# A change to a kernel

A Trainium2 kernel in raw Bass. Each change is traced through the code before it is run; then its result is given, and at the end why.

## The inputs

From the reference program:

~~~python
D_MODEL = 1024
BATCH = 1
SEQ = 2048
DEPTH = 1
N_META = 16
GDN_HEADS = 4
GDN_DK = 128
GDN_DV = 128
GDN_CONV = 4
GDN_CHUNK = 64
GDN_QK = GDN_HEADS * GDN_DK
D_GDN = GDN_HEADS * GDN_DV
GDN_CONV_CH = 2 * GDN_QK + D_GDN
SB_HEADS = 8
SB_DH = 64
SB_BLOCK = 128
D_SB = SB_HEADS * SB_DH
D_MIX = D_GDN + D_SB
IN_SPLIT_SIZES = (GDN_QK, GDN_QK, D_GDN, GDN_HEADS, GDN_HEADS, D_GDN, D_SB, D_SB, D_SB)
D_IN = 2 * GDN_QK + 2 * D_GDN + 2 * GDN_HEADS + 3 * D_SB
D_FF = 2816
FFN_CONV = 3
NORM_EPS = 1e-6
kernel_name = "hymba_gdn_stickbreak_convffn_layer"
_drawn_inputs = setup_inputs
def setup_inputs(seed: int = 0) -> dict:
    key = jax.random.key(seed)
    ks = jax.random.split(key, 20)
    f32 = jnp.float32
    nrm = lambda k, shape, s: jax.random.normal(k, shape, f32) * s
    dt = jnp.exp(jax.random.uniform(ks[5], (DEPTH, GDN_HEADS), f32, math.log(1e-3), math.log(1e-1)))
    return {
        "x": nrm(ks[0], (BATCH, SEQ, D_MODEL), 1.0),
        "meta_tokens": nrm(ks[1], (N_META, D_MODEL), 1.0),
        "attn_pre_norm": 1.0 + nrm(ks[2], (DEPTH, D_MODEL), 0.02),
        "w_in": nrm(ks[3], (DEPTH, D_MODEL, D_IN), D_MODEL ** -0.5),
        "gdn_conv_w": nrm(ks[4], (DEPTH, GDN_CONV, GDN_CONV_CH), GDN_CONV ** -0.5),
        "gdn_A_log": jnp.log(jax.random.uniform(ks[6], (DEPTH, GDN_HEADS), f32, 1.0, 16.0)),
        "gdn_dt_bias": dt + jnp.log(-jnp.expm1(-dt)),
        "gdn_norm_w": 1.0 + nrm(ks[7], (DEPTH, GDN_DV), 0.02),
        "sb_norm_w": 1.0 + nrm(ks[8], (DEPTH, SB_HEADS, SB_DH), 0.02),
        "w_out": nrm(ks[9], (DEPTH, D_MIX, D_MODEL), D_MIX ** -0.5),
        "attn_post_norm": 1.0 + nrm(ks[10], (DEPTH, D_MODEL), 0.02),
        "ffn_pre_norm": 1.0 + nrm(ks[11], (DEPTH, D_MODEL), 0.02),
        "w_ffn_up": nrm(ks[12], (DEPTH, D_MODEL, 2 * D_FF), D_MODEL ** -0.5),
        "ffn_conv_w": nrm(ks[13], (DEPTH, FFN_CONV, 2 * D_FF), FFN_CONV ** -0.5),
        "ffn_conv_b": nrm(ks[14], (DEPTH, 2 * D_FF), 0.01),
        "w_ffn_down": nrm(ks[15], (DEPTH, D_FF, D_MODEL), D_FF ** -0.5),
        "ffn_post_norm": 1.0 + nrm(ks[16], (DEPTH, D_MODEL), 0.02),
    }
def setup_inputs(seed=0):
    import zlib
    import numpy as np
    out = dict(_drawn_inputs(seed))
    spreads = {}
    factors = {'gdn_norm_w': 6.625,
     'sb_norm_w': 4.114,
     'attn_post_norm': 3.519,
     'ffn_pre_norm': 3.388,
     'ffn_conv_b': 7.084,
     'ffn_post_norm': 4.95}
    for name, (base, spread) in spreads.items():
        noise = np.random.default_rng([zlib.crc32(name.encode()), seed]).standard_normal(out[name].shape)
        drawn = base * np.exp(spread * noise) if base else spread * noise
        out[name] = __import__('jax').numpy.asarray(drawn.astype(out[name].dtype))
    for name, factor in factors.items():
        out[name] = (out[name] * factor).astype(out[name].dtype)
    return out
~~~

## The kernel

This version passes the check below. Parts that the changes do not touch are left out, as marked.

~~~python
from contextlib import ExitStack
import concourse.bass as bass
from concourse import mybir
F32 = mybir.dt.float32
F32R = mybir.dt.float32r
U32 = mybir.dt.uint32
ALU = mybir.AluOpType
ACT = mybir.ActivationFunctionType
AX_X = mybir.AxisListType.X
P = 128
D = 1024
KT = D // P
SEQ = 2048
N_META = 16
NT = SEQ // P + 1
LP = NT * P
PAD = LP - SEQ - N_META
GH = 4
SBH = 8
DH = 64
# ... lines 21 to 24 left out
BLK = 512
IN_BLOCKS = [(0, P)] + [(P + BLK * b, BLK) for b in range(SEQ // BLK)]
NB = len(IN_BLOCKS)
FF = 2816
FT = FF // P
LEVELS = 7
class Pool:
# ... lines 32 to 37 left out
    def sem(self, name):
        return self.nc.alloc_semaphore(name=f"{self.tag}_{name}")
    def sems(self, name, n):
        return [self.sem(f"{name}{i}") for i in range(n)]
def own_waits(eng, gate, *waits):
    for sem, value in waits:
        eng.wait_ge(sem, value)
    eng.sem_inc(gate, 1)
def norm_and_transpose(nc, h0, pre_w, ident_d, u_hi, u_lo):
    with ExitStack() as ctx:
        m = Pool(nc, ctx, "n")
        SLOTS = 4
# ... lines 50 to 58 left out
        const_in = m.sem("const_in")
        x_in = m.sems("x_in", SLOTS)
        ssq_ok, var_ok, rstd_ok = m.sems("ssq_ok", SLOTS), m.sems("var_ok", SLOTS), m.sems("rstd_ok", SLOTS)
        power_ok, pool_gate, act_gate = m.sem("power_ok"), m.sem("pool_gate"), m.sem("act_gate")
        u_ok, tr_ok, hi_ok, lo_ok = m.sems("u_ok", SLOTS), m.sems("tr_ok", SLOTS), m.sems("hi_ok", SLOTS), m.sems("lo_ok", SLOTS)
# ... lines 64 to 74 left out
        def _(sp):
# ... lines 76 to 82 left out
        def _(pool):
            nc.gpsimd.memset(power[:], -0.5).then_inc(power_ok, 1)
            pool.wait_ge(power_ok, 1)
            def body(t, s, n):
                own_waits(pool, pool_gate, (ssq_ok[s], n + 1), (u_ok[s], n))
                nc.gpsimd.tensor_scalar(var[:, s:s + 1], ssq[:, s:s + 1], 1.0 / D, EPS,
                                        ALU.mult, ALU.add).then_inc(var_ok[s], 1)
                pool.wait_ge(var_ok[s], n + 1)
# ... lines 91 to 94 left out
        def _(act):
            act.wait_ge(power_ok, 1)
            def squares(t, s, n):
                act.wait_ge(x_in[s], (n + 1) * 16)
                act.wait_ge(tr_ok[s], n * 2)
                act.wait_ge(var_ok[s], n)
                nc.scalar.activation(u[:, s], x[:, s], ACT.Square, accum_out=ssq[:, s:s + 1]).then_inc(ssq_ok[s], 1)
            def body(t, s, n):
                for b in range(2):
                    own_waits(act, act_gate, (tr_ok[s], n * 2 + b + 1))
                    nc.scalar.copy(u_hi[:, 4 * b:4 * b + 4, bass.ts(t, P)], tr[s][b][:]).then_inc(hi_ok[s], 1)
            tiles(act, body, squares)
        @block.vector
        def _(dve):
# ... lines 109 to 113 left out
            def body(t, s, n):
                for b in range(2):
                    dve.wait_ge(hi_ok[s], n * 2 + b + 1)
                    hi = u_hi[:, 4 * b:4 * b + 4, bass.ts(t, P)]
                    nc.vector.tensor_tensor(u_lo[:, 4 * b:4 * b + 4, bass.ts(t, P)], tr[s][b][:], hi.bitcast(F32),
                                            ALU.subtract).then_inc(lo_ok[s], 1)
            tiles(dve, body, scale)
        @block.tensor
        def _(pe):
            pe.wait_ge(const_in, 32)
            def body(t, s, n):
                pe.wait_ge(u_ok[s], n + 1)
                for b in range(2):
                    pe.wait_ge(lo_ok[s], n * 2)
# ... lines 128 to 132 left out
def project_in(nc, w_in, conv_w_d, ones_d, exp_bias_d, u_hi, u_lo, proj):
    H = CONV_W - 1
    with ExitStack() as ctx:
        m_ = Pool(nc, ctx, "i")
# ... lines 137 to 147 left out
        const_in, memset_ok = m_.sem("const_in"), m_.sem("memset_ok")
        pool_gate, act_gate = m_.sem("pool_gate"), m_.sem("act_gate")
        w_in_ok, hi_ok, lo_ok = m_.sems("w_in_ok", 2), m_.sems("hi_ok", 2), m_.sems("lo_ok", 2)
        acc_last, stored = m_.sems("acc_last", 2), m_.sems("stored", 2)
        acc_ok, acc_used = m_.sems("acc_ok", NB - 1), m_.sems("acc_used", NB)
        tap_ok = m_.sem("tap_ok")
        conv_ok, silu_ok, sq_ok = m_.sem("conv_ok"), m_.sem("silu_ok"), m_.sem("sq_ok")
        nrm_ok, ln_ok, exp_ok, scaled = m_.sem("nrm_ok"), m_.sem("ln_ok"), m_.sem("exp_ok"), m_.sem("scaled")
# ... lines 156 to 172 left out
        def _(sp):
# ... lines 174 to 176 left out
            def load(m, s, n):
                sp.wait_ge(lo_ok[s], n)
# ... lines 179 to 202 left out
        def _(pool):
# ... lines 204 to 206 left out
            def hi(m, s, n):
                own_waits(pool, pool_gate, (w_in_ok[s], n * 16 + 16), (acc_last[s], n))
                nc.gpsimd.tensor_copy(w_hi[:, s], w_raw[:, s]).then_inc(hi_ok[s], 1)
# ... lines 210 to 214 left out
        def _(pe):
            pe.wait_ge(const_in, 48)
            def main(m, s, n, between=None):
                pe.wait_ge(lo_ok[s], n + 1)
# ... lines 219 to 227 left out
            def sums(m, s, b):
                off, w = IN_BLOCKS[b]
                if b == 0:
                    pe.wait_ge(sq_ok, m + 1)
# ... lines 232 to 242 left out
        def _(act):
# ... lines 244 to 247 left out
            def step(m, s, n, norm_behind):
                if not isinstance(m, int) or m > 1:
                    act.wait_ge(scaled, m - 1 if not isinstance(m, int) or m <= T_V else T_V)
# ... lines 251 to 265 left out
                if norm_behind or isinstance(m, int) and m == 0:
                    act.wait_ge(silu_ok, m + 1)
                    nc.scalar.activation(stage[:, s, H:H + LP], out[:, s], ACT.Square).then_inc(sq_ok, 1)
# ... lines 269 to 284 left out
        def _(dve):
            dve.wait_ge(const_in, 48)
            dve.wait_ge(memset_ok, 2)
            def lo(s, n):
                dve.wait_ge(hi_ok[s], n + 1)
                nc.vector.tensor_tensor(w_lo[:, s], w_raw[:, s], w_hi[:, s].bitcast(F32),
                                        ALU.subtract).then_inc(lo_ok[s], 1)
# ... lines 292 to 312 left out
def delta_net(nc, proj, a_log, dt_bias, norm_w_d, ones_d, ident_d, tri_d, neg_d, mask_l_d, mask_u_d, y_t):
    with ExitStack() as ctx:
        m_ = Pool(nc, ctx, "g")
# ... lines 316 to 343 left out
        const_in, gates = m_.sem("const_in"), m_.sem("gates")
        mem_ok, gate_step, gate_ps = m_.sem("mem_ok"), m_.sem("gate_step"), m_.sem("gate_ps")
        pool_gate, dve_gate = m_.sem("pool_gate"), m_.sem("dve_gate")
# ... lines 347 to 370 left out
        def _(sp):
# ... lines 372 to 384 left out
        def _(pool):
# ... lines 386 to 389 left out
            def body(chunks):
# ... lines 391 to 400 left out
                for c, s, n in chunks:
                    own_waits(pool, pool_gate, (ssq_ok[s], n + 1), (on_ok[s], n))
                    nc.gpsimd.tensor_scalar(var[:, s], ssq[:, s], 1.0 / P, EPS, ALU.mult, ALU.add)\
                      .then_inc(var_ok[s], 1)
                    pool.wait_ge(var_ok[s], n + 1)
# ... lines 406 to 408 left out
        def _(act):
# ... lines 410 to 457 left out
        def _(dve):
# ... lines 459 to 479 left out
            nc.vector.tensor_tensor(soft[:], g_last[:], g_cum[:], ALU.subtract).then_inc(gate_step, 1)
            dve.wait_ge(gates, 1)
            dve.wait_ge(mem_ok, 2)
            def body(chunks):
# ... lines 484 to 489 left out
                for c, s, n in chunks:
                    dve.wait_ge(gb_ok[s], n + 1)
                    dve.wait_ge(decay_ok[s], n)
                    nc.vector.tensor_tensor(expo[:, s], b_x[s][:], at(c, g_cum), ALU.subtract).then_inc(diff_ok[s], 1)
# ... lines 494 to 509 left out
                for c, s, n in chunks:
# ... lines 511 to 518 left out
                    nc.vector.tensor_tensor(o_sq[:, s], o[:, s], o[:, s], ALU.mult).then_inc(sq_ok[s], 1)
                    dve.wait_ge(sq_ok[s], n + 1)
                    dve.wait_ge(var_ok[s], n)
# ... lines 522 to 535 left out
        def _(pe):
# ... lines 537 to 548 left out
            def body(chunks):
# ... lines 550 to 596 left out
                first, second = chunks[0], chunks[1] if len(chunks) > 1 else None
                for lv in range(L):
                    y_product(lv, *first)
# ... lines 600 to 603 left out
                    x_product(lv, *first)
                    u_product(lv, *first)
# ... lines 606 to 636 left out
def stick_breaking(nc, proj, norm_w_d, ident_d, strict_d, y_t):
    GRP = BLK // P
    with ExitStack() as ctx:
        m_ = Pool(nc, ctx, "s")
        q_raw, k_raw, v_raw = m_.sb("q_raw", [P, LP]), m_.sb("k_raw", [P, LP]), m_.sb("v_raw", [DH, LP])
        q_st = m_.sb("q_st", [P, LP], F32R)
        k_hi, k_lo = m_.sb("k_hi", [P, LP], F32R), m_.sb("k_lo", [P, LP], F32R)
        v = m_.sb("v", [P, NT, DH])
        LOOK = 3
        ROWS = LOOK + 2
        c_row, a_row = m_.sb("c_row", [P, ROWS, LP]), m_.sb("a_row", [P, ROWS, LP])
        a_t = m_.sb("a_t", [P, 3, GRP, P])
        o, o_sq = m_.sb("o", [P, NT, DH]), m_.sb("o_sq", [P, NT, DH])
        yt = m_.sb("yt", [DH, LP])
# ... lines 651 to 653 left out
        floor = m_.sb("floor", [P, LP])
        norm_w = m_.sb("norm_w", [P, SBH, DH])
        b_z = [m_.ps(f"b_z{b}", [P, BLK]) for b in range(3)]
        b_t = [m_.ps(f"b_t{b}", [P, GRP, P]) for b in range(3)]
        b_o = [m_.ps(f"b_o{b}", [P, BLK // DH, DH]) for b in range(2)]
        const_in, mem_ok, stored = m_.sem("const_in"), m_.sem("mem_ok"), m_.sem("stored")
        qk_in, v_in = m_.sem("qk_in"), m_.sem("v_in")
        hi_ok, lo_ok, vt_ok = m_.sem("hi_ok"), m_.sem("lo_ok"), m_.sem("vt_ok")
        z_ok, sig_ok, diag_ok = m_.sem("z_ok"), m_.sem("sig_ok"), m_.sem("diag_ok")
        scan_ok, att_ok, t_ok = m_.sem("scan_ok"), m_.sem("att_ok"), m_.sem("t_ok")
        ev_ok = m_.sems("ev_ok", 3)
        av_ok, o_ok = m_.sem("av_ok"), m_.sem("o_ok")
        sq_ok, sum_ok, var_ok, rstd_ok, scaled, y_ok = (m_.sem(n) for n in
                                                        ("sq_ok", "sum_ok", "var_ok", "rstd_ok", "scaled", "y_ok"))
        yt_ps, gates = m_.sem("yt_ps"), m_.sems("gate", 2)
        block = ctx.enter_context(nc.Block())
        groups = [(bq, j, min(GRP, bq + 1 - j * GRP)) for bq in range(NT) for j in range(-(-(bq + 1) // GRP))]
        NG = len(groups)
        first = [next(i for i, g in enumerate(groups) if g[0] == bq) for bq in range(NT)] + [NG]
        V_GROUPS = [(t, min(BLK // DH, NT - t)) for t in range(0, NT, BLK // DH)]
# ... lines 674 to 682 stand in the diff
            return bq % (LOOK + 1) if bq < SHORT else (bq - SHORT) % (LOOK + 2)
        def row_before(bq):
            for back in (0, 1):
                for x in range(bq - 1 if back == 0 else NT - 1, -1, -1):
                    if row_of(x) == row_of(bq):
                        return back, x
        PIECES = [slice(0, BLK), slice(BLK, LP)]
        def plan(fin):
            seq = [("v", i) for i in range(NV)]
            for bq in range(NT):
                if bq + LOOK == NT:
                    seq += [("next split", 0)]
                ts = [("t", i) for i in range(first[bq], first[bq + 1])]
                if fin and bq == FIN_AT:
                    seq += [("y", i) for i in range(NY)]
                if bq + LOOK < NT:
                    zs = [("z", i) for i in range(first[bq + LOOK], first[bq + LOOK + 1])]
                    for k in range(max(len(zs), len(ts))):
                        seq += zs[k:k + 1] + ts[k:k + 1]
                else:
                    row = bq + LOOK - NT
                    seq += ts + [("next z", i) for i in range(first[row], first[row + 1])]
                if bq + LOOK == NT:
                    seq += [("next split", 1)]
            return seq
        BEFORE = [("next split", 0)] + [("next z", i) for i in range(first[LOOK])] + [("next split", 1)]
        TURNS0 = [w for w in plan(False) if w[0] in "vty"]
        TURNS = [w for w in plan(True) if w[0] in "vty"]
        LAST_TURNS = [("y", i) for i in range(NY)]
        def uses(turns, bank):
            return len(range(bank, len(turns), 3))
        def heads(eng, body, finish):
            body(0, TURNS0, [0, 0, 0])
            with eng.Fori(1, SBH) as hd:
                body(hd, TURNS, [(hd - 1) * uses(TURNS, b) + uses(TURNS0, b) for b in range(3)])
            finish(SBH - 1, LAST_TURNS, [(SBH - 1) * uses(TURNS, b) + uses(TURNS0, b) for b in range(3)])
        def turn(turns, base, kind, i):
            j = turns.index((kind, i))
            return j % 3, base[j % 3] + j // 3
        def free_bank(eng, used, hd, i):
            if not isinstance(hd, int) or hd * NG + i >= 3:
# ... lines 724 to 726 left out
        def _(sp):
            for tile, dram in consts:
                sp.dma_start(tile[:], dram).then_inc(const_in, 16)
            rows = proj.rearrange("t p k -> (t p) k")
            def load_part(hd, kind, dst, ready):
                src = rows[bass.ds((T_SB + 4 * kind) * P + hd * DH, DH), :]
                sp.dma_start(dst, src).then_inc(ready, 16)
            def load_qk(hd):
                for kind, dst in ((0, q_raw[0:DH]), (0, q_raw[DH:P]), (1, k_raw[0:DH]), (1, k_raw[DH:P])):
                    load_part(hd, kind, dst, qk_in)
            load_qk(0)
            load_part(0, 2, v_raw[:], v_in)
            with sp.Fori(1, SBH) as hd:
                sp.wait_ge(lo_ok, hd * len(PIECES))
                load_qk(hd)
                sp.wait_ge(vt_ok, hd * NV)
                load_part(hd, 2, v_raw[:], v_in)
            sp.wait_ge(lo_ok, SBH * len(PIECES))
            load_qk(SBH)
        @block.gpsimd
        def _(pool):
            nc.gpsimd.memset(power[:], -0.5).then_inc(mem_ok, 1)
            nc.gpsimd.memset(floor[:, 0:LP - P], 0.0).then_inc(mem_ok, 1)
            pool.wait_ge(const_in, 16 * len(consts))
            nc.gpsimd.tensor_scalar(floor[:, LP - P:LP], strict[:], -1.0, 1.0, ALU.mult, ALU.add).then_inc(mem_ok, 1)
            pool.wait_ge(mem_ok, 3)
            def rstd_of(hd):
                pool.wait_ge(var_ok, hd + 1)
# ... lines 755 to 761 stand in the diff
                    pool.wait_ge(sig_ok, hd * NG + first[bq + 1])
                    nc.gpsimd.tensor_tensor(a_row[:, r, d], a_row[:, r, d], strict[:], ALU.mult).then_inc(diag_ok, 1)
                    pool.wait_ge(diag_ok, hd * NT + bq + 1)
                    pool.wait_ge(scan_ok, hd * NT + bq + 1)
                    for i in range(first[bq], first[bq + 1]):
                        _, j, w = groups[i]
                        lo = j * BLK
# ... lines 769 to 774 stand in the diff
            act.wait_ge(mem_ok, 3)
            def evacuate(hd, turns, base, kind, i):
                b, n = turn(turns, base, kind, i)
                if kind == "y":
                    t, w = Y_GROUPS[i]
# ... lines 780 to 782 left out
                    nc.scalar.copy(yt[:, t * P:(t + w) * P], b_t[b][0:DH, 0:w].rearrange("p g k -> p (g k)"))\
                      .then_inc(ev_ok[b], 1)
                    if i == NY - 1:
                        act.wait_ge(ev_ok[b], n + 1)
                        act.dma_start(y_t[4:8].rearrange("t p k -> (t p) k")[bass.ds(hd * DH, DH), :], yt[:])\
                           .then_inc(stored, 16)
                elif kind == "v":
                    t, w = V_GROUPS[i]
                    act.wait_ge(vt_ok, hd * NV + i + 1)
                    act.wait_ge(av_ok, hd * NG)
                    nc.scalar.copy(v[:, t:t + w], b_t[b][:].rearrange("p g k -> p (g k)")[:, 0:w * DH]
                                   .rearrange("p (t k) -> p t k", k=DH)).then_inc(ev_ok[b], 1)
                else:
                    w = groups[i][2]
# ... lines 797 to 799 left out
            def split(hd, piece):
                cols = PIECES[piece]
                act.wait_ge(qk_in, hd * 64 + 64)
                act.wait_ge(z_ok, hd * NG)
                nc.scalar.copy(q_st[:, cols], q_raw[:, cols])
                nc.scalar.copy(k_hi[:, cols], k_raw[:, cols]).then_inc(hi_ok, 1)
            def sigmoids(hd, i):
                bq, j, w = groups[i]
                r, cols = row_of(bq), slice(j * BLK, j * BLK + w * P)
                act.wait_ge(z_ok, hd * NG + i + 1)
                back, block_before = row_before(bq)
                if j == 0 and not (back and isinstance(hd, int) and hd == 0):
                    act.wait_ge(t_ok, (hd - back) * NG + first[block_before + 1])
                nc.scalar.activation(c_row[:, r, cols], b_z[i % 3][:, 0:w * P], ACT.Sigmoid, scale=-float(DH) ** -0.5)
                nc.scalar.activation(a_row[:, r, cols], b_z[i % 3][:, 0:w * P], ACT.Sigmoid,
                                     scale=float(DH) ** -0.5).then_inc(sig_ok, 1)
            def body(hd, turns, base):
                for kind, i in plan(turns is TURNS):
# ... lines 818 to 821 left out
                    elif kind == "next split":
                        split(hd + 1, i)
                    elif kind == "v" or kind == "y" or on_act(i):
                        evacuate(hd - 1 if kind == "y" else hd, turns, base, kind, i)
                    if kind == "t" and i + 1 == first[groups[i][0] + 1]:
                        for e, bq in enumerate(O_ENDS):
                            if groups[i][0] == min(bq + 1, NT - 1):
                                low, high = 8 * e, min(8 * e + 8, NT)
                                act.wait_ge(av_ok, hd * NG + first[bq + 1])
# ... lines 831 to 833 left out
            for kind, i in BEFORE:
                (split if kind == "next split" else sigmoids)(0, i)
            def finish(hd, turns, base):
                for i in range(NY):
                    evacuate(hd, turns, base, "y", i)
            heads(act, body, finish)
            act.wait_ge(stored, SBH * 16)
        @block.vector
        def _(dve):
            dve.wait_ge(mem_ok, 3)
            def norm(hd):
                dve.wait_ge(o_ok, (hd + 1) * len(O_ENDS))
                nc.vector.tensor_tensor(o_sq[:], o[:], o[:], ALU.mult).then_inc(sq_ok, 1)
                dve.wait_ge(sq_ok, hd + 1)
                nc.vector.reduce_sum(ssq[:], o_sq[:], axis=AX_X).then_inc(sum_ok, 1)
                dve.wait_ge(sum_ok, hd + 1)
                dve.wait_ge(rstd_ok, hd)
                nc.vector.tensor_scalar(var[:], ssq[:], 1.0 / DH, EPS, ALU.mult, ALU.add).then_inc(var_ok, 1)
            def scale(hd):
                dve.wait_ge(rstd_ok, hd + 1)
                dve.wait_ge(yt_ps, hd * NY)
                nc.vector.tensor_tensor(o_sq[:], o[:], rstd[:].unsqueeze(2).to_broadcast([P, NT, DH]),
                                        ALU.mult).then_inc(scaled, 1)
                dve.wait_ge(scaled, hd + 1)
                w = norm_w[:, bass.ds(hd, 1), :].to_broadcast([P, NT, DH])
                nc.vector.tensor_tensor(o_sq[:], o_sq[:], w, ALU.mult).then_inc(y_ok, 1)
            def scan(hd, bq):
                K = (bq + 1) * P
                row = c_row[:, row_of(bq), 0:K][:, ::-1]
                dve.wait_ge(sig_ok, hd * NG + first[bq + 1])
                nc.vector.tensor_tensor_scan(out=row, data0=row, data1=floor[:, LP - K:LP][:, ::-1], initial=1.0,
                                             op0=ALU.mult, op1=ALU.max).then_inc(scan_ok, 1)
            def split(hd, piece):
                cols = PIECES[piece]
                dve.wait_ge(hi_ok, hd * len(PIECES) + piece + 1)
                nc.vector.tensor_tensor(q_st[DH:P, cols], q_raw[DH:P, cols], q_st[DH:P, cols].bitcast(F32),
                                        ALU.subtract)
                nc.vector.tensor_tensor(k_lo[:, cols], k_raw[:, cols], k_hi[:, cols].bitcast(F32),
                                        ALU.subtract).then_inc(lo_ok, 1)
# ... lines 873 to 886 stand in the diff
                            continue
                        b, n = turn(turns, base, "t", i)
                        dve.wait_ge(t_ok, hd * NG + i + 1)
# ... lines 890 to 901 stand in the diff
            heads(dve, body, finish)
        @block.tensor
        def _(pe):
            pe.wait_ge(const_in, 16 * len(consts))
            def y_out(hd, turns, base, i):
                b, n = turn(turns, base, "y", i)
                own_waits(pe, gates[1], (y_ok, hd + 1), (ev_ok[b], n))
                t, w = Y_GROUPS[i]
                for k in range(w):
                    last = nc.tensor.transpose(b_t[b][0:DH, k], o_sq[:, t + k], ident[:])
                last.then_inc(yt_ps, 1)
            def scores(hd, i):
                bq, j, w = groups[i]
                if i == 0 or i == first[GRP]:
                    pe.wait_ge(lo_ok, hd * len(PIECES) + (1 if i == 0 else 2))
                free_bank(pe, sig_ok, hd, i)
                cols = slice(j * BLK, j * BLK + w * P)
                nc.tensor.matmul(b_z[i % 3][:, 0:w * P], q_st[:, bq * P:bq * P + P], k_hi[:, cols],
                                 start=True, stop=False)
                nc.tensor.matmul(b_z[i % 3][:, 0:w * P], q_st[:, bq * P:bq * P + P], k_lo[:, cols],
                                 start=False, stop=True).then_inc(z_ok, 1)
            for kind, i in BEFORE:
                if kind == "next z":
                    scores(0, i)
            def body(hd, turns, base):
                for kind, i in plan(turns is TURNS):
                    if kind == "v":
                        b, n = turn(turns, base, "v", i)
# ... lines 930 to 932 left out
                        for k in range(w):
                            last = nc.tensor.transpose(flat[:, k * DH:(k + 1) * DH],
                                                       v_raw[:, (t + k) * P:(t + k + 1) * P], ident[0:DH, 0:DH])
                        last.then_inc(vt_ok, 1)
# ... lines 937 to 940 left out
                    elif kind == "t":
                        b, n = turn(turns, base, "t", i)
                        bq, j, w = groups[i]
                        pe.wait_ge(att_ok, hd * NG + i + 1)
                        pe.wait_ge(ev_ok[b], n)
                        for k in range(w):
                            c0 = (j * GRP + k) * P
# ... lines 948 to 954 left out
                    elif kind == "y":
                        y_out(hd - 1, turns, base, i)
            pending = []
            def product(hd, bq, j, w, i, b, n):
# ... lines 959 to 961 left out
                for k in range(w):
                    kb = j * GRP + k
# ... lines 964 to 968 left out
def project_out(nc, y_t, w_out, h0, post_w, pre_w, ident_d, h2, u2_hi_d, u2_lo_d):
    with ExitStack() as ctx:
        m_ = Pool(nc, ctx, "o")
        w_raw = m_.sb("w_raw", [P, 2, D])
        w_hi, w_lo = m_.sb("w_hi", [P, KT, D], F32R), m_.sb("w_lo", [P, KT, D], F32R)
        y_raw = m_.sb("y_raw", [P, 2, KT, P])
        y_hi, y_lo = m_.sb("y_hi", [P, 2, KT, P], F32R), m_.sb("y_lo", [P, 2, KT, P], F32R)
        x = m_.sb("x", [P, 2, D])
        mix, h, u, junk = m_.sb("mix", [P, D]), m_.sb("h", [P, 2, D]), m_.sb("u", [P, 2, D]), m_.sb("junk", [P, D])
        t_hi, t_lo = m_.sb("t_hi", [P, 2, KT, P], F32R), m_.sb("t_lo", [P, 2, KT, P], F32R)
# ... lines 979 to 985 left out
        const_in, power_ok, wh_ok, wl_ok = (m_.sem(n) for n in ("const_in", "power_ok", "wh_ok", "wl_ok"))
        w_in = m_.sems("w_in", 2)
        y_in, x_in, hi_ok, lo_ok, acc_ok = (m_.sems(n, 2) for n in ("y_in", "x_in", "hi_ok", "lo_ok", "acc_ok"))
        tr_ok, th_ok, tl_ok, h_st, u_st = (m_.sems(n, 2) for n in ("tr_ok", "th_ok", "tl_ok", "h_st", "u_st"))
        sqa, suma, vara, rstda, sqb, varb, rstdb = (m_.sem(n) for n in
                                                    ("sqa", "suma", "vara", "rstda", "sqb", "varb", "rstdb"))
        mix_ok, h_ok, u_ok = m_.sem("mix_ok"), m_.sem("h_ok"), m_.sem("u_ok")
        pool_gate, sp_gate = m_.sem("pool_gate"), m_.sem("sp_gate")
        block = ctx.enter_context(nc.Block())
        def walk(eng, step, last):
            step(0, 0, 0, True, False)
            step(1, 1, 0, True, False)
            with eng.Fori(1, NT // 2) as i:
# ... lines 999 to 1004 left out
        def _(sp):
# ... lines 1006 to 1008 left out
            def load(t, s, n):
                sp.wait_ge(lo_ok[s], n)
# ... lines 1011 to 1014 left out
            for k in range(KT):
# ... lines 1016 to 1018 left out
            def step(t, s, n, more, behind):
                if more:
                    load(t + 1, 1 - s, n + s)
                if behind:
# ... lines 1023 to 1035 left out
        def _(pool):
            nc.gpsimd.memset(power[:], -0.5).then_inc(power_ok, 1)
            pool.wait_ge(power_ok, 1)
            def step(t, s, n, more, behind):
# ... lines 1040 to 1054 left out
        def _(act):
            act.wait_ge(power_ok, 1)
            def hi(t, s, n):
                act.wait_ge(y_in[s], 16 * n + 16)
                act.wait_ge(acc_ok[s], n)
                nc.scalar.copy(y_hi[:, s], y_raw[:, s]).then_inc(hi_ok[s], 1)
# ... lines 1061 to 1087 left out
        def _(dve):
            dve.wait_ge(const_in, 48)
            def lo(t, s, n):
                dve.wait_ge(hi_ok[s], n + 1)
                nc.vector.tensor_tensor(y_lo[:, s], y_raw[:, s], y_hi[:, s].bitcast(F32), ALU.subtract)\
                  .then_inc(lo_ok[s], 1)
# ... lines 1094 to 1125 left out
        def _(pe):
# ... lines 1127 to 1135 left out
            def step(t, s, n, more, behind):
                pe.wait_ge(lo_ok[s], n + 1)
# ... lines 1138 to 1150 left out
def ffn(nc, w_units, conv_w_d, conv_b_d, post_w, ident_d, h2, u2_hi_d, u2_lo_d, out):
    KC = 3
    HALO = KC - 1
    NBLK = SEQ // BLK
    PER = 34
    TOK = BLK // P
    with ExitStack() as ctx:
        m_ = Pool(nc, ctx, "f")
# ... lines 1159 to 1177 left out
        const_in, power_ok, u_in, uh_ok = (m_.sem(n) for n in ("const_in", "power_ok", "u_in", "uh_ok"))
# ... lines 1179 to 1181 left out
        gelu_ok, gated_ok, gh_ok, gl_ok = (m_.sem(n) for n in ("gelu_ok", "gated_ok", "gh_ok", "gl_ok"))
        down_ok, tr_ok, f_ok = (m_.sems(n, 2) for n in ("down_ok", "tr_ok", "f_ok"))
        sq_ok, var_ok, rstd_ok, scaled, normed, res_ok, stored = (
            m_.sem(n) for n in ("sq_ok", "var_ok", "rstd_ok", "scaled", "normed", "res_ok", "stored"))
        h_in = m_.sems("h_in", 2)
        act_gate, pool_gate, dve_gate, pe_gate = (m_.sem(n) for n in ("act_gate", "pool_gate", "dve_gate", "pe_gate"))
        block = ctx.enter_context(nc.Block())
        def blocks(eng, body):
            body(0)
            with eng.Fori(1, NBLK) as b:
                body(b)
        def up_tiles(eng, step):
            with eng.Fori(0, FT) as j:
                step(j)
        def down_units(i, mc, e):
            u = 3 * mc + e
            return u % 2, i * 3 + (FT + u // 2)
        def down_tiles(eng, step, last):
            step(0, 0, False)
            with eng.Fori(0, KT // 2 - 1) as i:
                step(i, 1, True)
                step(i, 2, True)
            step(KT // 2 - 1, 1, True)
            last(KT // 2 - 1, 1)
        def tile_count(b, i, mc):
            return b * (KT // 2) + (i + mc // 2)
        @block.sync
        def _(sp):
# ... lines 1210 to 1213 left out
            def load_u(b):
                for dst, src in ((u_hi, u2_hi_d), (u_lo, u2_lo_d)):
                    if isinstance(b, int):
# ... lines 1217 to 1223 left out
            def body(b):
                if not isinstance(b, int):
                    sp.wait_ge(unit_ok[1], b * PER - PER + FT)
                    load_u(b)
                if isinstance(b, int):
                    with sp.Fori(1, FT + 1) as i:
# ... lines 1230 to 1232 left out
                with sp.Fori(FT + 1 if isinstance(b, int) else 1, PER) as i:
# ... lines 1234 to 1240 left out
        def _(pool):
# ... lines 1242 to 1244 left out
            def rstd_of(b):
                own_waits(pool, pool_gate, (sq_ok, b * TOK + TOK), (rstd_ok, b), (scaled, b * TOK))
                nc.gpsimd.tensor_scalar(var[:], ssq[:], 1.0 / D, EPS, ALU.mult, ALU.add).then_inc(var_ok, 1)
                pool.wait_ge(var_ok, b + 1)
                nc.gpsimd.tensor_tensor(rstd[:], var[:], power[:], ALU.pow).then_inc(rstd_ok, 1)
            def load_h(b, t):
                if not isinstance(b, int) or t >= 2:
                    own_waits(pool, pool_gate, (res_ok, b * TOK + t - 1))
                pool.dma_start(h[:, t % 2], h2[bass.ds(b * BLK + (t + 1) * P, P), :]).then_inc(h_in[t % 2], 16)
            def store(b, t):
                own_waits(pool, pool_gate, (res_ok, b * TOK + t + 1))
                pool.dma_start(out[bass.ds(b * BLK + t * P, P), :], f[:, t]).then_inc(stored, 16)
            def body(b):
# ... lines 1258 to 1260 left out
                for t in range(TOK):
# ... lines 1262 to 1264 left out
                    pool.wait_ge(scaled, b * TOK + t + 1)
                    nc.gpsimd.tensor_tensor(f[:, t], f[:, t], post_row[:], ALU.mult).then_inc(normed, 1)
                    pool.wait_ge(normed, b * TOK + t + 1)
                    pool.wait_ge(h_in[t % 2], b * (8 * TOK) + (t // 2) * 16 + 16)
                    nc.gpsimd.tensor_tensor(f[:, t], f[:, t], h[:, t % 2], ALU.add).then_inc(res_ok, 1)
                    store(b, t)
                    if t + 2 < TOK:
                        load_h(b, t + 2)
            body(0)
            with pool.Fori(1, NBLK - 1) as b:
                body(b)
            for t in range(2):
                load_h(NBLK - 1, t)
            rstd_of(NBLK - 1)
            for t in range(TOK):
                store(NBLK - 1, t)
                if t + 2 < TOK:
                    load_h(NBLK - 1, t + 2)
            pool.wait_ge(stored, 16 * NBLK * TOK)
        @block.scalar
        def _(act):
# ... lines 1286 to 1290 left out
            def body(b):
                def up(j):
                    c = b * FT + j
                    for g in range(2):
                        hi(g, b * PER + j + 1)
                        own_waits(act, act_gate, (conv_ok[g], c),
                                  *([(tail_ok[g], c - (FT - 1))] if not isinstance(b, int) else []))
                        if isinstance(b, int):
                            act.wait_ge(halo_ok[g], j + 1)
                            nc.scalar.copy(stage[:, g, 0:HALO], b_halo[g][:])
                        else:
                            nc.scalar.copy(stage[:, g, 0:HALO],
                                           tail[:, bass.ds(j, 1), g, :].rearrange("p a k -> p (a k)"))
                        nc.scalar.copy(stage[:, g, HALO:], b_up[g][:]).then_inc(staged[g], 1)
                        own_waits(act, act_gate, (staged[g], c + 1))
                        nc.scalar.copy(tail[:, bass.ds(j, 1), g, :].rearrange("p a k -> p (a k)"),
                                       stage[:, g, BLK:BLK + HALO]).then_inc(tail_ok[g], 1)
                    act.wait_ge(conv_ok[0], c + 1)
                    act.wait_ge(gated_ok, c)
                    nc.scalar.activation(gelu[:], conv[:, 0], ACT.Gelu_apprx_tanh).then_inc(gelu_ok, 1)
                    own_waits(act, act_gate, (gated_ok, c + 1))
                    nc.scalar.copy(g_hi[:, bass.ds(j, 1), :].rearrange("p a k -> p (a k)"), gated[:])\
                      .then_inc(gh_ok, 1)
                up_tiles(act, up)
                def down_step(i, mc, behind):
                    for e in range(3):
                        s, place = down_units(i, mc, e)
                        hi(s, b * PER + place + 1)
                    m = tile_count(b, i, mc)
                    s, place = down_units(i, mc, 2)
                    act.wait_ge(unit_ok[s], b * PER + place + 1)
                    act.wait_ge(tr_ok[mc % 2], m)
                    nc.scalar.copy(down[:, mc % 2], b_down[mc % 2][:]).then_inc(down_ok[mc % 2], 1)
                down_tiles(act, down_step, lambda i, mc: None)
                for s in range(2):
                    act.wait_ge(f_ok[s], b * (KT // 2) + KT // 2)
                act.wait_ge(var_ok, b)
                for t in range(TOK):
                    if t or not isinstance(b, int):
                        act.wait_ge(sq_ok, b * TOK + t)
                    nc.scalar.activation(junk[:], f[:, t], ACT.Square,
                                         accum_out=ssq[:, t:t + 1]).then_inc(sq_ok, 1)
            for s in range(2):
                hi(s, 0)
            blocks(act, body)
        @block.vector
        def _(dve):
            dve.wait_ge(const_in, 64)
            dve.wait_ge(u_in, 32)
            nc.vector.tensor_tensor(u_halo[:], u_hi[:, :, 0:HALO].bitcast(F32), u_lo[:, :, 0:HALO].bitcast(F32),
                                    ALU.add).then_inc(uh_ok, 1)
            def lo(s, n):
                dve.wait_ge(wh_ok[s], n + 1)
                nc.vector.tensor_tensor(w_lo[:, s], w_raw[:, s], w_hi[:, s].bitcast(F32), ALU.subtract)\
                  .then_inc(wl_ok[s], 1)
            def body(b):
                def up(j):
                    c = b * FT + j
                    for g in range(2):
                        lo(g, b * PER + j + 1)
                        dve.wait_ge(staged[g], c + 1)
                        if g == 0:
                            dve.wait_ge(gelu_ok, c)
                        taps = conv_w[:, bass.ds(j, 1), :].rearrange("p a k -> p (a k)")
                        bias = conv_b[:, bass.ds(j, 1), :].rearrange("p a k -> p (a k)")
                        o = conv[:, g]
                        k = g * KC
                        nc.vector.tensor_scalar(o, stage[:, g, HALO:], taps[:, k + 2:k + 3], bias[:, g:g + 1],
                                                ALU.mult, ALU.add).then_inc(tap_ok[g], 1)
                        for t in (1, 2):
                            dve.wait_ge(tap_ok[g], c * 2 + t)
                            nc.vector.scalar_tensor_tensor(
                                out=o, in0=stage[:, g, HALO - t:HALO - t + BLK], scalar=taps[:, k + 2 - t:k + 3 - t],
                                in1=o, op0=ALU.mult, op1=ALU.add).then_inc(tap_ok[g] if t == 1 else conv_ok[g], 1)
                    dve.wait_ge(gelu_ok, c + 1)
                    dve.wait_ge(conv_ok[1], c + 1)
                    dve.wait_ge(gl_ok, c)
                    nc.vector.tensor_tensor(gated[:], gelu[:], conv[:, 1], ALU.mult).then_inc(gated_ok, 1)
                    dve.wait_ge(gh_ok, c + 1)
                    nc.vector.tensor_tensor(g_lo[:, bass.ds(j, 1), :].rearrange("p a k -> p (a k)"), gated[:],
                                            g_hi[:, bass.ds(j, 1), :].rearrange("p a k -> p (a k)").bitcast(F32),
                                            ALU.subtract).then_inc(gl_ok, 1)
                up_tiles(dve, up)
                def f_out(i, mc):
                    own_waits(dve, dve_gate, (tr_ok[mc % 2], tile_count(b, i, mc) + 1))
                    nc.vector.tensor_copy(f[:, :, bass.ds(i * (2 * P) + mc * P, P)], b_tr[mc % 2][:])\
                      .then_inc(f_ok[mc % 2], 1)
                def down_step(i, mc, behind):
                    for e in range(3):
                        s, place = down_units(i, mc, e)
                        lo(s, b * PER + place + 1)
                        if behind and e == 1:
                            f_out(i, mc - 1)
                if not isinstance(b, int):
                    own_waits(dve, dve_gate, (stored, b * (16 * TOK)))
# ... lines 1386 to 1389 left out
            for t in range(TOK):
                n = (NBLK - 1) * TOK + t
                dve.wait_ge(rstd_ok, NBLK)
# ... lines 1393 to 1398 left out
        def _(pe):
            pe.wait_ge(const_in, 64)
            pe.wait_ge(uh_ok, 1)
            def body(b):
                own_waits(pe, pe_gate, (u_in, b * 32 + 32))
                def up(j):
                    c = b * FT + j
                    parts = [(k, a, u) for k in range(KT) for a, u in ((w_hi, u_hi), (w_hi, u_lo), (w_lo, u_hi))]
                    for g in range(2):
                        pe.wait_ge(wl_ok[g], b * PER + j + 1)
                        pe.wait_ge(staged[g], c)
                        if isinstance(b, int):
                            for k in range(KT):
                                last = nc.tensor.matmul(b_halo[g][:], w_raw[:, g, k], u_halo[:, k],
                                                        start=(k == 0), stop=(k == KT - 1))
                            last.then_inc(halo_ok[g], 1)
                        for i, (k, a, u) in enumerate(parts):
                            last = nc.tensor.matmul(b_up[g][:], a[:, g, k], u[:, k, HALO:],
                                                    start=(i == 0), stop=(i == len(parts) - 1))
                        last.then_inc(unit_ok[g], 1)
                up_tiles(pe, up)
                pe.wait_ge(gl_ok, b * FT + FT)
                def transposes(i, mc):
                    m = tile_count(b, i, mc)
                    pe.wait_ge(down_ok[mc % 2], m + 1)
                    pe.wait_ge(f_ok[mc % 2], m)
                    for t in range(TOK):
                        last = nc.tensor.transpose(b_tr[mc % 2][:, t], down[:, mc % 2, t * P:(t + 1) * P], ident[:])
                    last.then_inc(tr_ok[mc % 2], 1)
                def down_step(i, mc, behind):
                    m = tile_count(b, i, mc)
                    for e in range(3):
                        s, place = down_units(i, mc, e)
                        pe.wait_ge(wl_ok[s], b * PER + place + 1)
                        if e == 0:
                            pe.wait_ge(down_ok[mc % 2], m)
                        rows = range(8 * e, min(8 * e + 8, FT))
                        parts = [(k, a, g) for k in rows for a, g in ((w_hi, g_hi), (w_hi, g_lo), (w_lo, g_hi))]
                        for k, a, g in parts:
                            last = nc.tensor.matmul(b_down[mc % 2][:], a[:, s, k - 8 * e], g[:, k],
                                                    start=(k == 0 and a is w_hi and g is g_hi),
                                                    stop=(k == FT - 1 and a is w_lo))
                        last.then_inc(unit_ok[s], 1)
                        if e == 0 and behind:
# ... lines 1443 to 1448 left out
def build(nc, h0, w_in, conv_w, ones_d, ident_d, exp_bias, pre_w, a_log, dt_bias, gdn_norm_w, tri, neg, mask_l,
          mask_u, sb_norm_w, strict, w_out, post_w, ffn_pre_w, w_ffn, ffn_conv_w, ffn_conv_b, ffn_post_w, out):
    proj = nc.dram_tensor("proj", (W_IN_TILES, P, LP), F32).ap()
    y_t = nc.dram_tensor("y_t", (KT, P, LP), F32).ap()
    h2 = nc.dram_tensor("h2", (LP, D), F32).ap()
    u2_hi = nc.dram_tensor("u2_hi", (P, KT, LP), F32).ap()
    u2_lo = nc.dram_tensor("u2_lo", (P, KT, LP), F32).ap()
    with ExitStack() as ctx:
        u_hi = ctx.enter_context(nc.sbuf_tensor("u_hi", [P, KT, LP], F32R))
        u_lo = ctx.enter_context(nc.sbuf_tensor("u_lo", [P, KT, LP], F32R))
# ... lines 1459 to 1464 left out
def kernel(x, meta_tokens, attn_pre_norm, w_in, gdn_conv_w, gdn_A_log, gdn_dt_bias, gdn_norm_w, sb_norm_w, w_out,
# ... lines 1466 to 1479 left out
    up = np.asarray(w_ffn_up[0]).reshape(KT, P, 2, FT, P).transpose(3, 2, 1, 0, 4).reshape(2 * FT, P, KT, P)
    down = np.concatenate([w_ffn_down[0], np.zeros((2 * P, D), np.float32)], axis=0)
    down = down.reshape(3, 8, P, KT, P).transpose(3, 0, 2, 1, 4).reshape(3 * KT, P, KT, P)
    arrays = {
        "h0": a(h0),
        "w_in": a(w_cols.reshape(KT, P, W_IN_TILES, P).transpose(2, 1, 0, 3)),
# ... lines 1486 to 1502 left out
        "w_ffn": np.concatenate([up, down], axis=0),
        "ffn_conv_w": a(np.asarray(ffn_conv_w[0]).reshape(3, 2, FT, P).transpose(3, 2, 1, 0).reshape(P, FT, 6)),
        "ffn_conv_b": a(np.asarray(ffn_conv_b[0]).reshape(2, FT, P).transpose(2, 1, 0)),
# ... lines 1506 to 1512 left out
~~~

## The check

Each version is built for the chip and then run in the instruction-level simulator with its race detector on. The run must end, and the outputs must be finite and agree with the reference within bounds. A version can fail by a data race, a semaphore race, a deadlock, NaN or inf, wrong values, a read of memory that it has not written, or a refusal by the build. The simulator fills memory that was never written with NaN and refuses most reads of bytes that still belong to an earlier tile.

## Change 1, to the kernel above

~~~diff
--- before.py
+++ after.py
@@ -674,9 +674,10 @@
         Y_GROUPS = [(t, min(GRP, NT - t)) for t in range(0, NT, GRP)]
         NV, NY = len(V_GROUPS), len(Y_GROUPS)
         O_ENDS = [7, 15, 16]
-        FIN_AT = 6
-        def on_act(turn):
-            return turn % 3 == 2
+        NORM_AT, RSTD_AT, SCALE_AT, FIN_AT = 1, 3, 4, 6
+        def on_act(i):
+            bq, j, _ = groups[i]
+            return j < 2 if bq >= 8 else j == 0 and bq >= 4
         LONG = NT % (LOOK + 1)
         SHORT = NT - LONG * (LOOK + 2)
         def row_of(bq):
@@ -755,7 +756,7 @@
                 nc.gpsimd.tensor_tensor(rstd[:], var[:], power[:], ALU.pow).then_inc(rstd_ok, 1)
             def body(hd, turns, base):
                 for bq in range(NT):
-                    if bq == FIN_AT and turns is TURNS:
+                    if bq == RSTD_AT and turns is TURNS:
                         rstd_of(hd - 1)
                     r = row_of(bq)
                     d = slice(bq * P, bq * P + P)
@@ -769,6 +770,15 @@
                         hi = min(lo + w * P, bq * P + P - 1)
                         nc.gpsimd.tensor_tensor(a_row[:, r, lo:hi], a_row[:, r, lo:hi], c_row[:, r, lo + 1:hi + 1],
                                                 ALU.mult).then_inc(att_ok, 1)
+                split(hd + 1)
+            def split(hd):
+                cols = PIECES[1]
+                pool.wait_ge(hi_ok, (hd + 1) * len(PIECES))
+                nc.gpsimd.tensor_tensor(q_st[DH:P, cols], q_raw[DH:P, cols], q_st[DH:P, cols].bitcast(F32),
+                                        ALU.subtract)
+                nc.gpsimd.tensor_tensor(k_lo[:, cols], k_raw[:, cols], k_hi[:, cols].bitcast(F32),
+                                        ALU.subtract).then_inc(lo_ok, 1)
+            split(0)
             heads(pool, body, lambda hd, t, b: rstd_of(hd))
         @block.scalar
         def _(act):
@@ -873,14 +883,14 @@
             AHEAD = LOOK - 1
             def body(hd, turns, base):
                 fin = turns is TURNS
-                if fin:
-                    norm(hd - 1)
                 for bq in range(NT):
+                    if fin and bq == NORM_AT:
+                        norm(hd - 1)
                     if bq + LOOK == NT:
                         split(hd + 1, 0)
                     ahead = bq + AHEAD
                     scan(hd + ahead // NT, ahead % NT)
-                    if fin and bq == FIN_AT:
+                    if fin and bq == SCALE_AT:
                         scale(hd - 1)
                     for i in range(first[bq], first[bq + 1]):
                         if on_act(i):
@@ -890,12 +900,9 @@
                         free_bank(dve, av_ok, hd, i)
                         w = groups[i][2]
                         nc.vector.tensor_copy(a_t[:, i % 3, 0:w], b_t[b][:, 0:w]).then_inc(ev_ok[b], 1)
-                    if bq + LOOK == NT:
-                        split(hd + 1, 1)
             split(0, 0)
             for bq in range(AHEAD):
                 scan(0, bq)
-            split(0, 1)
             def finish(hd, turns, base):
                 norm(hd)
                 scale(hd)
~~~

### Trace

1. The diff, hunk by hunk.
- Hunk 1: new constants NORM_AT=1, RSTD_AT=3, SCALE_AT=4; FIN_AT stays 6. `on_act` now depends on (bq, j), which moves evacuations of `b_t` into `a_t` between ACT and DVE (`ev_ok`).
- Hunk 2: Pool runs `rstd_of(hd - 1)` at bq 3 instead of 6 (`var_ok`, `rstd_ok`).
- Hunk 3: Pool gets a `split` for `PIECES[1]`, called once before `heads` and at the end of each body. It touches `q_st[DH:P]`, `q_raw`, `k_lo`, `k_raw`, `k_hi`, `hi_ok`, `lo_ok`.
- Hunk 4: DVE `norm` moves to bq 1 and `scale` to bq 4.
- Hunk 5: DVE's `split(hd + 1, 1)` and `split(0, 1)` are removed, with their waits on `hi_ok`.

2. Numbers. NT=17, GRP=4, LOOK=3. Groups per bq: 1 for bq 0–3, 2 for 4–7, 3 for 8–11, 4 for 12–15, 5 for 16. NG = 4+8+12+16+5 = 45. first = 0,1,2,3,4,6,8,10,12,15,18,21,24,28,32,36,40,45. In the bodies, ACT's and DVE's splits stand at bq 14. `PIECES[0]` is columns 0:512 and `PIECES[1]` is 512:2176.

3. Legality of the Pool split. All operands are SBUF, so Pool's lack of PSUM access is not touched. Both inputs and the output of the first op start at partition 64, and those of the second at 0, so the start partitions agree. The two ops touch different tensors, so no Q7 core reads what another wrote in the op before. The outputs are float32r; whether Pool may write that from `tensor_tensor`, the Trainium skill does not say. In `project_in` Pool writes `w_hi` by `tensor_copy`, but its declaration is left out. This stays an open build risk. Pool reads `q_st` and `k_hi` after `hi_ok >= (hd+1)*2`, which only ACT increments, so ACT's copies come first.

4. `lo_ok` now has two incrementers. DVE adds 1 after `hi_ok >= 2hd+1` (piece 0). Pool adds 1 after `hi_ok >= 2hd+2` (piece 1). Before the change both came from DVE's in-order queue. PE waits `pe.wait_ge(lo_ok, hd * len(PIECES) + (1 if i == 0 else 2))`. Can the value 2hd+1 be reached by Pool's increment while DVE's piece 0 is unfinished? Then `scores(hd, 0)` would read `q_st[:, 0:128]` and `k_lo[:, 0:128]` before DVE wrote them.

5. Head 0. ACT runs `BEFORE`: split(0,0) giving `hi_ok`=1, then sigmoids 0, 1, 2, then split(0,1) giving `hi_ok`=2. Sigmoid 0 waits `z_ok >= 1`. That needs `scores(0, 0)`, which needs `lo_ok >= 1`. Pool cannot increment until `hi_ok`=2, which follows sigmoid 0 on ACT's FIFO queue. So only DVE can give the value 1, and Pool's increment is ordered after it through PE and ACT.

6. Head 1, prepared inside body 0. The plan at bq 14 is: next split 0, t 32–35, next z 0 (row = 14+3−17 = 0, first[0]..first[1]), next split 1. ACT's handling of "next z" is in lines 818–821, which are left out. The function it has for this, `sigmoids(1, 0)`, waits `z_ok >= 46`, and that needs `lo_ok >= 3` on PE. `hi_ok`=4 comes after it on ACT, so 3 is DVE's and 4 is Pool's. A printed chain gives the same order: Pool's `split(1)` follows its bq 16 block, which waits `scan_ok >= 17`; DVE issues that scan at bq 14 (ahead=16), directly after `split(1, 0)`. Head 7 preparing head 8 has the same shape, with values 17 and 18. The suspicion closes on these two chains.

7. Waits for the even values. `scores(hd, 4)` waits 2hd+2. SP waits `lo_ok >= hd*2` before overwriting `q_raw` and `k_raw`. Two increments exist per head, and head hd's DVE increment needs `hi_ok` after `qk_in >= hd*64+64`, which needs that SP load. So the even value means both pieces are done. Totals: DVE 1+8 = 9, Pool 1+8 = 9, sum 18; SP's last wait is 16 and `load_qk(8)` feeds the final splits.

8. Who reads piece 1 first? Scores 0–3 have bq ≤ 3, so q columns stay below 512 and k columns are at most 512 wide. Score 4 (bq 4, q columns 512:640) is the first reader and carries the wait. Overwrite of `k_lo` against the previous head's scores: ACT's split waits `z_ok >= hd*NG` before `hi_ok` rises, and Pool waits on that.

9. Can the later Pool split deadlock? Pool's split(1) follows `att_ok`=45 of head 0. PE needs `lo_ok >= 4` at z 4 of head 1, in bq 1 of body 1, after t 44 of head 0. Pool's bq 16 needs `sig_ok >= 45` (issued at bq 13 on ACT) and `scan_ok >= 17`. `hi_ok`=4 needs next z 0, which PE issues after t 32–35; those need `att_ok`=36, Pool's bq 14. None of these lies behind the split. At start, Pool's split(0) waits `hi_ok`=2, and sigmoids 0–2 skip the `t_ok` wait for head 0, so nothing needs Pool's body. PE only stalls.

10. New `on_act` and `ev_ok`. ACT takes j=0 for bq 4–7 and j=0,1 for bq ≥ 8; DVE takes the rest. Each turn still has exactly one evacuator, since both engines test the same function. `ev_ok[b]` had both engines as incrementers already: TURNS0 has 3+45 = 48 turns, TURNS has 53, so banks shift across the five y turns. PE fills bank b for use n only after `ev_ok[b] >= n`, and the evacuation of use n waits for that fill (`t_ok`, `vt_ok`; the y wait is left out). So the increments per bank form a chain whichever engine makes them, and one bank has one reader at a time. `a_t[:, i % 3]` is guarded by `free_bank(dve, av_ok, ...)` on DVE; ACT's copy in 797–799 is left out.

11. Cycles from the new split of turns? DVE at bq runs scan(bq+2), needing sigmoids issued in ACT's bq−1 section, then its own turns. ACT's turns at bq wait `t_ok` and earlier products, which need evacuations of earlier groups, all earlier in plan order on both engines. At bq 14: DVE takes 34, 35, ACT 32, 33; DVE's split waits `hi_ok`=3, which ACT issues before them. No back edge appears.

12. Norm chain for head 1. DVE `norm(0)` at bq 1 waits `o_ok >= 3`, made in ACT's body 0. Pool at bq 3 waits `var_ok >= 1`; of Pool's body 1, DVE's bq 0 work needs only `att_ok` of bq 0. DVE `scale(0)` at bq 4 follows scan(6) and waits `rstd_ok >= 1`. Pool reaches bq 3 after bq 2, needing scans up to 2. Scan(6) needs sigmoids in ACT's bq 3 section, whose `t_ok` waits name earlier rows. PE's z 8, 9 surround t 3, which needs Pool's bq 3 after `rstd_of`; that needs only `norm`, already past. `scale` waits `yt_ps >= hd*NY`, and `y_out` at bq 6 waits `y_ok`.

13. `o` overwrite. ACT rewrites `o[0:8]` after t 14 (end of bq 8). `scale` reads `o` at DVE bq 4; `y_ok` gates PE's y turns at bq 6, ahead of the products behind `av_ok >= hd*45+12`. `norm` rewriting `o_sq`: previous transposes at bq 6 of the prior body precede the products behind `o_ok`. `rstd` rewrite at Pool follows `var_ok`, issued by DVE after the prior `scale`. All ordered.

14. Weighing. The two-engine `lo_ok` was the strongest candidate for a fault, and steps 5–7 order every increment. No deadlock cycle was found. The riskiest new access is Pool's write of `k_lo` and `q_st[DH:P]`, closed by `pool.wait_ge(hi_ok, (hd + 1) * len(PIECES))` and PE's wait at `i == first[GRP]`. Residual risks are the float32r output on Pool and a detector stricter than the chains traced. The version should pass.

Verdict before the run: it passes the check (chance of passing: 72 in 100).

### Result

The version failed with a data race.

~~~text
RaceCondition: Serialization hazard (Pool instruction with Q7 core 0 reading SBUF partitions 64-79 then Pool instruction with Q7 core 4 reading SBUF partitions 64-79): the earlier instruction is Pool instruction #182 and engine Pool is only synchronized with Pool instructions through #181 when the current instruction issues; two Q7 cores both reading, or both writing, the same 16 SBUF partitions at the same time can corrupt data and hang the Pool engine (seen on trn2 hardware). Make the Pool engine wait for the earlier instruction's completion before it issues the current one.
Earlier instruction:
I-3589 :  PL TensorTensor wait:S[s_hi_ok]>=2 out=[dt.float32r@s_q_st_set+139776:[[2176, 64], [1, 1664]]] in=[dt.float32@s_q_raw_set+139776:[[2176, 64], [1, 1664]], dt.float32@s_q_st_set+139776:[[2176, 64], [1, 1664]]] op=AluOpType.subtract 
Current instruction:
I-3590 :  PL TensorTensor out=[dt.float32r@s_k_lo_set+512:[[2176, 128], [1, 1664]]] in=[dt.float32@s_k_raw_set+512:[[2176, 128], [1, 1664]], dt.float32@s_k_hi_set+512:[[2176, 128], [1, 1664]]] op=AluOpType.subtract  update:S[s_lo_ok]++1
~~~

## Trying a fix

Step 3 of the trace looked for one Q7 core reading another's output, but the message concerns two cores reading the same partitions. Cores count from an operand's start partition. In Pool's `split`, the earlier op #182 starts at `DH` = 64, so its core 0 reads partitions 64-79. The current op on `k_raw` and `k_hi` starts at 0, so its core 4 reads them too. Nothing waits between, and Pool is synchronized only through #181. The new `split` in change 1 set this off. The same slip stands at its entry: in each body the last `a_row` product, starting at 0, precedes the `q_st[DH:P]` op with no wait, because `hi_ok` rises from ACT's bq 14 section. `split(0)` follows `mem_ok >= 3` and is safe. The repair here waits for both Pool completions. `att_ok` serves the entry; `mem_ok`, otherwise at 3 forever in the printed lines, can count the first op without a new semaphore.

~~~diff
--- before.py
+++ after.py
@@ -774,7 +774,9 @@
             def split(hd):
                 cols = PIECES[1]
+                pool.wait_ge(att_ok, hd * NG)
                 pool.wait_ge(hi_ok, (hd + 1) * len(PIECES))
                 nc.gpsimd.tensor_tensor(q_st[DH:P, cols], q_raw[DH:P, cols], q_st[DH:P, cols].bitcast(F32),
-                                        ALU.subtract)
+                                        ALU.subtract).then_inc(mem_ok, 1)
+                pool.wait_ge(mem_ok, hd + 4)
                 nc.gpsimd.tensor_tensor(k_lo[:, cols], k_raw[:, cols], k_hi[:, cols].bitcast(F32),
                                         ALU.subtract).then_inc(lo_ok, 1)
~~~

The entry wait covers the 45 products of each finished head, and `mem_ok >= hd + 4` follows three start increments plus one per split, ending at 12. Both waits name earlier Pool work, so neither adds a deadlock. The extra `mem_ok` increments come after Pool's wait for 3, hence after those that the other waits count. Later Pool operands start at 0. A fault in the moved evacuations or the shared `lo_ok`, hidden until now, is the remaining risk. Chance of passing: 85 in 100.

The patched version passed the check.

The run confirms that the version passes with both waits; the entry wait on `att_ok` was not tested alone, and the patched version was not run on a chip. The patch cures the fault, keeps the whole change and gives up only the Q7 cores' overlap across the two waits. "Later Pool operands start at 0" is false: each later `split` again starts `q_st[DH:P, cols]` at 64, behind that entry wait.

## Why change 1 failed

The message gives the rule: two Q7 cores may not both read, or both write, the same 16 partitions at the same time, even in different tensors. Before the change DVE, which has no Q7 cores, ran this pair. The Trainium skill, "GPSIMD Engine Reference", agrees that consecutive Pool instructions are no barrier between cores. The message reports possible corruption and hangs on trn2; this kernel was not run on a chip.

The trace in hindsight. Step 3 closed the pair with "no Q7 core reads what another wrote in the op before", which excludes read-after-write only. It compared start partitions within each instruction, not from one instruction to the next.

Step 9 says that Pool's `split(1)` follows `att_ok`=45. It follows it in issue order; without a wait, it does not follow the completion of that product.

Step 14 named `pool.wait_ge(hi_ok, (hd + 1) * len(PIECES))` as closing the riskiest access. That wait orders Pool after ACT, but orders neither of `split`'s ops after the Pool op in front of it.

The doubt of step 3 about float32r falls: the patched version keeps both such outputs on Pool and passed. It also keeps `lo_ok` with two incrementing engines, so the run agrees with the order traced in steps 5–7.

To carry over. When back-to-back instructions move from DVE to Pool, compare their start partitions, with the Pool instructions in front of them that Pool has not waited for included: if these differ and the ranges that both read, or both write, overlap, put a completion wait or an explicit drain between them, even when they touch different tensors.
